# A change to a kernel

A Trainium2 kernel in Tile. Each change is traced through the code before it is run; then its result is given, and at the end why.

## The inputs

From the reference program:

~~~python
D_MODEL = 1024
BATCH = 1
SEQ = 2048
DEPTH = 1
D_MIX = D_MODEL
ATTN_WIDTH = D_MIX // 2
SSM_WIDTH = D_MIX - ATTN_WIDTH
QK_NOPE_DIM = 128
QK_ROPE_DIM = 64
V_HEAD_DIM = 128
N_ATTN_HEADS = ATTN_WIDTH // V_HEAD_DIM
Q_RANK = D_MODEL // 4
KV_RANK = D_MODEL // 8
ROPE_THETA = 10000.0
Q_BLOCK = 128
SSM_GROUP_CH = 16
SSM_GROUPS = SSM_WIDTH // SSM_GROUP_CH
SSM_STATE = 64
DT_MIN = 1e-3
DT_MAX = 1e-1
EPS = 1e-6
SPLITS = (Q_RANK, KV_RANK, QK_ROPE_DIM, ATTN_WIDTH, SSM_WIDTH, SSM_WIDTH)
D_IN = sum(SPLITS)
kernel_name = "hymba_mla_s5_sandwich_encoder"
_drawn_inputs = setup_inputs
def setup_inputs(seed: int = 0) -> dict:
    key = jax.random.key(seed)
    ks = jax.random.split(key, 24)
    f32 = jnp.float32
    L, G, P, H = DEPTH, SSM_GROUPS, SSM_STATE, SSM_GROUP_CH
    def nrm(k, shape, std):
        return jax.random.normal(k, shape, f32) * std
    def gain(k, n):
        return 1.0 + 0.05 * jax.random.normal(k, (L, n), f32)
    x = jax.random.normal(ks[0], (BATCH, SEQ, D_MODEL), f32)
    inc = jax.random.randint(ks[1], (BATCH, SEQ), 1, 3, dtype=jnp.int32)
    positions = jnp.cumsum(inc, axis=1, dtype=jnp.int32) - 1
    n_idx = jnp.arange(P, dtype=f32)
    lam_re = -0.5 + 0.01 * jax.random.normal(ks[2], (L, 2, G, P), f32)
    lam_im = math.pi * n_idx + 0.01 * jax.random.normal(ks[3], (L, 2, G, P), f32)
    log_dt = jax.random.uniform(ks[4], (L, 2, G), f32, math.log(DT_MIN), math.log(DT_MAX))
    return {
        "x": x,
        "positions": positions,
        "pre_norm_g": gain(ks[5], D_MODEL),
        "w_in": nrm(ks[6], (L, D_MODEL, D_IN), D_MODEL ** -0.5),
        "q_norm_g": gain(ks[7], Q_RANK),
        "w_uq": nrm(ks[8], (L, Q_RANK, N_ATTN_HEADS * (QK_NOPE_DIM + QK_ROPE_DIM)), Q_RANK ** -0.5),
        "kv_norm_g": gain(ks[9], KV_RANK),
        "w_ukv": nrm(ks[10], (L, KV_RANK, N_ATTN_HEADS * (QK_NOPE_DIM + V_HEAD_DIM)), KV_RANK ** -0.5),
        "attn_out_g": gain(ks[11], ATTN_WIDTH),
        "s5_lam_re": lam_re,
        "s5_lam_im": lam_im,
        "s5_log_dt": log_dt,
        "s5_b_re": nrm(ks[12], (L, 2, G, P, H), (2.0 * H) ** -0.5),
        "s5_b_im": nrm(ks[13], (L, 2, G, P, H), (2.0 * H) ** -0.5),
        "s5_c_re": nrm(ks[14], (L, 2, G, H, P), (2.0 * P) ** -0.5),
        "s5_c_im": nrm(ks[15], (L, 2, G, H, P), (2.0 * P) ** -0.5),
        "s5_d": nrm(ks[16], (L, SSM_WIDTH), 1.0),
        "w_glu": nrm(ks[17], (L, SSM_WIDTH, SSM_WIDTH), SSM_WIDTH ** -0.5),
        "b_glu": nrm(ks[18], (L, SSM_WIDTH), 0.02),
        "ssm_out_g": gain(ks[19], SSM_WIDTH),
        "w_out": nrm(ks[20], (L, D_MIX, D_MODEL), D_MIX ** -0.5),
        "post_norm_g": gain(ks[21], D_MODEL),
    }
def setup_inputs(seed=0):
    import zlib
    import numpy as np
    out = dict(_drawn_inputs(seed))
    spreads = {}
    factors = {'s5_lam_re': 200.0,
     'b_glu': 8.0,
     'ssm_out_g': 9.221,
     'q_norm_g': 4.24,
     'attn_out_g': 4.163,
     's5_log_dt': 22.216,
     's5_b_re': 29.328,
     's5_b_im': 29.008,
     's5_c_re': 29.104,
     's5_c_im': 29.056,
     's5_lam_im': 8.0}
    for name, (base, spread) in spreads.items():
        noise = np.random.default_rng([zlib.crc32(name.encode()), seed]).standard_normal(out[name].shape)
        drawn = base * np.exp(spread * noise) if base else spread * noise
        out[name] = __import__('jax').numpy.asarray(drawn.astype(out[name].dtype))
    for name, factor in factors.items():
        out[name] = (out[name] * factor).astype(out[name].dtype)
    return out
~~~

## The kernel

This version passes the check below. Parts that the changes do not touch are left out, as marked.

~~~python
import math
from contextlib import ExitStack
import numpy as np
import concourse.bass as bass
import concourse.tile as tile
from concourse import mybir
from concourse.masks import make_identity
from concourse._compat import with_exitstack
F32 = mybir.dt.float32
F32R = mybir.dt.float32r
BF16 = mybir.dt.bfloat16
I32 = mybir.dt.int32
AF = mybir.ActivationFunctionType
ALU = mybir.AluOpType
AX = mybir.AxisListType
PSUM = bass.MemoryType.PSUM
DRAM = bass.MemoryType.DRAM
P = 128
SEQ = 2048
DM = 1024
KD = DM // P
NT = SEQ // P
NH = 4
QR = 256
ROPE = 64
HALF = ROPE // 2
NZ = 448
NG = 32
GH = 16
T = 16
EPS = 1e-6
SCALE = (128 + 64) ** -0.5
MAGIC = 1.5 * 2.0 ** 23
TWO_PI = 2.0 * math.pi
# ... lines 35 to 40 left out
GELU_C = math.sqrt(2.0 / math.pi)
GELU_A = 0.044715
BUDGET = 1560
MANUAL = {mybir.EngineType.PE, mybir.EngineType.Activation, mybir.EngineType.DVE, mybir.EngineType.Pool, mybir.EngineType.SP}
def f32(a):
    return a.bitcast(F32)
class Metered:
    def __init__(self, eng):
        self.eng, self.n = eng, 0
    def __getattr__(self, name):
        f = getattr(self.eng, name)
        def call(out, *a, **k):
            self.n += 60 + math.prod(out.shape[1:])
            return f(out, *a, **k)
        return call
class Scratch:
    def __init__(self, pool, shape, tag):
        self.pool, self.shape, self.tag = pool, list(shape), tag
    def __call__(self):
        n = math.prod(self.shape[1:])
        t = self.pool.tile([P, 32 if n <= 32 else 512], F32, tag=self.tag, name=self.tag)[:, :n]
        return t.rearrange("p (a b) -> p a b", b=self.shape[2]) if len(self.shape) == 3 else t
def reduce_angle(eng, sc, out, ang):
    k = sc()
    eng.tensor_scalar(k, ang, 1.0 / TWO_PI, MAGIC, ALU.mult, ALU.add)
    eng.tensor_scalar(k, k, MAGIC, None, ALU.subtract)
    yield
    eng.scalar_tensor_tensor(out, k, -PI_1, ang, ALU.mult, ALU.add)
    for c in (PI_2, PI_3, PI_4):
        yield
        eng.scalar_tensor_tensor(out, k, -c, out, ALU.mult, ALU.add)
    yield
def sincos(eng, sc, sin_out, cos_out, r):
# ... lines 74 to 80 left out
    yield
    s2 = sc()
    eng.scalar_tensor_tensor(s2, a, 1.0, r, ALU.add, ALU.mult)
    c = [(-1.0) ** n / math.factorial(2 * n) for n in range(1, 8)]
    eng.tensor_scalar(a, z, c[6], None, ALU.mult)
# ... lines 86 to 88 left out
    yield
    eng.scalar_tensor_tensor(sin_out, a, 1.0, s2, ALU.add, ALU.mult)
    yield
    eng.scalar_tensor_tensor(cos_out, s2, -0.5, s2, ALU.mult, ALU.mult)
    eng.tensor_scalar(cos_out, cos_out, 1.0, None, ALU.add)
    yield
def exp_of(eng, sc, pool, out, x):
# ... lines 96 to 107 left out
    e = pool.tile(sc.shape, I32, tag="expi", name="expi")
# ... lines 109 to 112 left out
def bc(ap, dims):
    return ap.to_broadcast(dims)
@with_exitstack
def tile_hymba(ctx, tc, x, pos, inv_freq, pre_g, w_in, q_g, w_uqT, w_uqr, kv_g, w_ukT, w_uv, attn_g,
# ... lines 117 to 120 left out
    V, A, G, PE, SP = nc.vector, nc.scalar, nc.gpsimd, nc.tensor, nc.sync
    xv = x.rearrange("(c s) d -> s c d", s=NT)
    ov = out.rearrange("(c s) d -> s c d", s=NT)
    dram = ctx.enter_context(tc.tile_pool(name="dram", bufs=1, space=DRAM))
    con = ctx.enter_context(tc.tile_pool(name="con", bufs=1))
    sm = ctx.enter_context(tc.tile_pool(name="sm", bufs=4))
    u_d = dram.tile([P, NT, 512], F32, tag="u_d", name="u_d")
    g_d = dram.tile([NT, P, 1024], F32, tag="g_d", name="g_d")
    z_d = dram.tile([NT, P, NZ], F32, tag="z_d", name="z_d")
    o_d = dram.tile([NT, P, 512], F32, tag="o_d", name="o_d")
    y_d = dram.tile([P, NT, 512], F32, tag="y_d", name="y_d")
    k_d = dram.tile([NG, GH, 33, GH], F32, tag="k_d", name="k_d")
    ident = con.tile([P, P], F32, tag="ident", name="ident")
    make_identity(nc, ident)
    nhalf = con.tile([P, 2], F32, tag="nhalf", name="nhalf")
    G.memset(nhalf, -0.5)
    kvg = con.tile([P, 1], F32, tag="kvg", name="kvg")
    kvgs = con.tile([P, 1], F32, tag="kvgs", name="kvgs")
    qg = con.tile([P, 2], F32, tag="qg", name="qg")
    qgs = con.tile([P, 2], F32, tag="qgs", name="qgs")
    preg = con.tile([P, KD], F32, tag="preg", name="preg")
    SP.dma_start(preg, pre_g)
    def small_consts():
        SP.dma_start(kvg, kv_g)
        V.tensor_scalar(kvgs, kvg, SCALE, None, ALU.mult)
        SP.dma_start(qg, q_g)
        V.tensor_scalar(qgs, qg, SCALE, None, ALU.mult)
    def rsqrt_of(ss, n, scale, eps=EPS):
        v = sm.tile([P, n], F32, tag=f"rv{n}", name="rv")
        r = sm.tile([P, n], F32, tag=f"rr{n}", name="rr")
        V.tensor_scalar(v, ss, scale, eps, ALU.mult, ALU.add)
        G.tensor_tensor(r, v, nhalf[:, :n], ALU.pow)
        return r
    def split(hi, lo, src, scale=None):
        if scale is None:
            A.activation(hi, src, AF.Copy)
            V.tensor_tensor(lo, src, f32(hi), ALU.subtract)
        else:
            A.activation(hi, src, AF.Copy, scale=scale)
            V.scalar_tensor_tensor(lo, src, scale, f32(hi), ALU.mult, ALU.subtract)
    def mm3(ps, ahi, alo, bhi, blo, first, last):
        PE.matmul(ps, ahi, bhi, start=first, stop=False)
        PE.matmul(ps, ahi, blo, start=False, stop=False)
        PE.matmul(ps, alo, bhi, start=False, stop=last)
    midp = ctx.enter_context(tc.tile_pool(name="mid", bufs=1, side="right"))
    ropec = midp.tile([P, NT, HALF], F32, tag="ropec", name="ropec")
    ropes = midp.tile([P, NT, 2, HALF], F32, tag="ropes", name="ropes")
# ... lines 168 to 173 left out
    tab_d = dram.tile([P, NG // 4, 4 * n_tab], F32, tag="tab_d", name="tab_d")
    def cmul3(eng2, out_ap, a1, b1, a2, b2, dims, tmp):
        V.tensor_tensor(out_ap, a1, b1, ALU.mult)
        eng2.tensor_tensor(tmp, a2, b2, ALU.mult)
        V.tensor_tensor(out_ap, out_ap, tmp, ALU.add)
    def build(vt, tmp, q_r, q_i, c1, c2, eng2):
        d = [P, 2, T, GH]
        v4 = vt.rearrange("p a (s h) -> p a s h", h=GH)
        t4 = tmp.rearrange("p a (s h) -> p a s h", h=GH)
        def q4(q):
            return bc(q.unsqueeze(1).unsqueeze(3), d)
        def c4(c):
            return bc(c.unsqueeze(2), d)
        cmul3(eng2, v4, q4(q_r), c4(c1), q4(q_i), c4(c2), d, t4)
    ph1, ph1a, ph1b, ph1g = ExitStack(), ExitStack(), ExitStack(), ExitStack()
    def pool(st, name, bufs, **kw):
        return st.enter_context(tc.tile_pool(name=name, bufs=bufs, reuse_waits="tile", **kw))
# ... lines 191 to 203 left out
    BLK = [("z", 0, NZ), ("u", 960, 512), ("ga", 448, 512), ("gs", 1472, 512)]
    wh, wl = {}, {}
    def load_raw(nm, c0, n, k):
        ring, tag = (stg, "st") if k % 4 == 3 else (s5t, "sc")
        raw = ring.tile([P, 512], F32, tag=tag, name=f"raw_{nm}{k}")
        SP.dma_start(raw[:, :n], w_in[k * P:(k + 1) * P, c0:c0 + n])
        return raw
    def split_w(nm, n, k, raw):
        if nm not in wh:
            wh[nm] = wp[nm].tile([P, KD, n], F32R, tag=f"wh_{nm}", name=f"wh_{nm}")
            wl[nm] = wp[nm].tile([P, KD, n], F32R, tag=f"wl_{nm}", name=f"wl_{nm}")
        split(wh[nm][:, k, :], wl[nm][:, k, :], raw[:, :n], preg[:, k:k + 1])
    def load_w(nm, c0, n, ks=range(KD)):
        for k in ks:
            split_w(nm, n, k, load_raw(nm, c0, n, k))
    def load_x(s):
        xt = xp.tile([P, DM], F32, tag="xt", name=f"xt{s}")
        SP.dma_start(xt, xv[s])
        return xt
    def norm_x(xt):
        junk = jp.tile([P, DM], BF16, tag="junk", name="junk")
        ss = sm.tile([P, 1], F32, tag="ss", name="ss")
        A.activation(junk, xt, AF.Square, accum_out=ss)
        r = rsqrt_of(ss, 1, 1.0 / DM)
        V.tensor_scalar(xt, xt, r, None, ALU.mult)
    def turn(xt):
        hh = hp.tile([P, KD, P], F32R, tag="hh", name="hh")
        hl = hp.tile([P, KD, P], F32R, tag="hl", name="hl")
        pts = []
        for j in range(2):
            pt = psT.tile([P, 4, P], F32, tag="pt", name="pt")
            for k in range(4):
                PE.transpose(pt[:, k, :], xt[:, (4 * j + k) * P:(4 * j + k + 1) * P], ident)
            pts.append(pt)
        for j in range(2):
            split(hh[:, 4 * j:4 * j + 4, :], hl[:, 4 * j:4 * j + 4, :], pts[j])
        return hh, hl
    def gemm(nm, n, hh, hl):
        ps = psZ.tile([P, 512], F32, tag="z", name=f"z_{nm}")
        for k in range(KD):
            mm3(ps[:, :n], hh[:, k, :], hl[:, k, :], wh[nm][:, k, :], wl[nm][:, k, :], k == 0, k == KD - 1)
        return ps
    def do_z(s, hh, hl):
        ps = gemm("z", NZ, hh, hl)
        z = stg.tile([P, 512], F32, tag="st", name="zst")
        A.activation(z[:, :NZ], ps[:, :NZ], AF.Copy)
        junk = jp.tile([P, DM], BF16, tag="junk", name="junk")
        ss = sm.tile([P, 2], F32, tag="ss2", name="ss2")
        A.activation(junk[:, :256], z[:, 0:256], AF.Square, accum_out=ss[:, 0:1])
        A.activation(junk[:, 256:384], z[:, 256:384], AF.Square, accum_out=ss[:, 1:2])
        v = sm.tile([P, 2], F32, tag="rv2", name="rv")
        r = sm.tile([P, 2], F32, tag="rr2", name="rr")
# ... lines 256 to 261 left out
    def do_u(s, hh, hl):
        ps = gemm("u", 512, hh, hl)
        st = stg.tile([P, 512], F32, tag="st", name="ust")
        A.activation(st, ps, AF.Copy)
        A.dma_start(u_d[:, s, :], st)
    def do_gate(s, nm, c, hh, hl):
        ps = gemm(nm, 512, hh, hl)
        t = stg.tile([P, 512], F32, tag="tt", name="tt", bufs=2)
        A.activation(t, ps, AF.Tanh, scale=0.5)
        st = stg.tile([P, 512], F32, tag="st", name="gst")
        V.scalar_tensor_tensor(st, t, 1.0, ps, ALU.add, ALU.mult)
        G.dma_start(g_d[s, :, c:c + 512], st)
    VM = Metered(V)
    def rope_tables():
        pi = s5p.tile([P, NT], I32, tag="pi", name="pi")
        pf = s5p.tile([P, NT], F32, tag="pf", name="pf")
        SP.dma_start(pi, pos)
        V.tensor_copy(pf, pi)
        inv = s5p.tile([P, HALF], F32, tag="inv", name="inv")
# ... lines 281 to 288 left out
    def s5_params():
        e = VM
        sc = Scratch(s5t, [P, NG], "scs")
        def new(tag, m=1):
            return s5p.tile([P, NG] + ([m] if m > 1 else []), F32, tag=tag, name=tag)
        def store(nm, ap):
            o, m = F[nm]
            G.dma_start(tab_d[:, :, o:o + 4 * m], ap.rearrange("p (q g) m -> p q (g m)", g=4))
        def neg(src, m):
            t_ = Scratch(s5t, [P, NG, m], "sc")()
            e.tensor_scalar(t_, src, -1.0, None, ALU.mult)
            return t_
# ... lines 301 to 303 left out
        for d in range(2):
            SP.dma_start(ld[64 * d:64 * d + 64, :], bc(log_dt[d:d + 1, :], [64, NG]))
        e.tensor_scalar(lr, lr, -1e-4, None, ALU.min)
        dt, a, b, r1, rT = new("dt"), new("pa"), new("pb"), new("r1"), new("rT")
# ... lines 308 to 347 left out
        while n < T:
            d = [P, NG, n]
            pr, pi_ = bc(wr[:, :, n:n + 1], d), bc(wi[:, :, n:n + 1], d)
            sr, si = wr[:, :, 1:n + 1], wi[:, :, 1:n + 1]
# ... lines 352 to 361 left out
            yield
        sg = Scratch(s5t, [P, NG, GH], "sc")
        for nm, w in (("qr", wr), ("qi", wi)):
            q = sg()
# ... lines 366 to 374 left out
        idx = s5p.tile([P, 16], F32, tag="idx", name="idx")
        G.iota(idx, [[1, 16]], base=0, channel_multiplier=0, allow_small_or_imprecise_dtypes=True)
        ep_r, ep_i = new("epr"), new("epi")
        for nm, src, m in (("b", phi, 16), ("a", ph16, 8)):
            d3 = [P, NG, m]
            sp = Scratch(s5t, d3, "sc")
            hi, lo = new("hi" + nm), new("lo" + nm)
# ... lines 382 to 398 left out
            if nm == "b":
                store("bs", so)
                store("bc", co)
            else:
                store("aa3", so)
                store("aa2", co)
# ... lines 405 to 407 left out
        br, bi = new("br", GH), new("bi", GH)
        d = [P, NG, GH]
        def cm(orr, oi, ar, ai, xr_, xi_):
            ar, ai = bc(ar.unsqueeze(2), d), bc(ai.unsqueeze(2), d)
# ... lines 412 to 442 left out
        pc = psK.tile([P, 512], F32, tag="k", name="pc")
        rawn = neg(rawi, GH)
        yield from wait_steps(1)
        for g in range(NG):
            o = pc[0:GH, g * GH:(g + 1) * GH]
            PE.matmul(o, br[:, g, :], rawr[:, g, :], start=True, stop=False)
            PE.matmul(o, bi[:, g, :], rawn[:, g, :], start=False, stop=True)
        dsk = s5p.tile([GH, NG], F32, tag="dsk", name="dsk")
        SP.dma_start(dsk, s5_d)
        yield from wait_steps(2)
        cst = sg()
        d16 = [GH, NG, GH]
        e.tensor_tensor(cst[0:GH], bc(dsk.unsqueeze(2), d16), bc(ident[0:GH, 0:GH].unsqueeze(1), d16), ALU.mult)
        e.tensor_tensor(cst[0:GH], cst[0:GH], pc[0:GH, :].rearrange("p (g h) -> p g h", g=NG), ALU.add)
        G.dma_start(k_d[:, :, 16, :].rearrange("g i h -> i g h"), cst[0:GH])
        yield
# ... lines 459 to 464 left out
    def tables():
        yield from rope_tables()
        yield from s5_params()
    gen = tables()
    def wait_steps(n):
        for _ in range(n):
            VM.n += BUDGET
            yield
    def step():
        VM.n -= BUDGET
        while VM.n < 0 and next(gen, "end") != "end":
            pass
    def blocks(ss, hs):
        for f in (lambda s, h: do_z(s, *h), lambda s, h: do_u(s, *h),
                  lambda s, h: do_gate(s, "ga", 0, *h), lambda s, h: do_gate(s, "gs", 512, *h)):
            for s, h in zip(ss, hs):
                f(s, h)
                yield
    def absorbed():
        uq = [s5t.tile([P, 512], F32, tag="sc", name=f"uqT{j}") for j in range(2)]
        ukT = s5t.tile([P, 512], F32, tag="sc", name="ukT")
# ... lines 486 to 490 left out
        for k in range(2):
            pw = psZ.tile([P, 512], F32, tag="z", name="pw")
# ... lines 493 to 497 left out
        raw = stg.tile([P, 2, 256], F32, tag="st", name="rawq")
# ... lines 499 to 513 left out
    for s in range(0, NT, 2):
        last = s + 2 == NT
        nxt = []
        blk = blocks((s, s + 1), hs)
        for n in range(4 if last else 8):
            next(blk)
            if s == 0 and n == 0:
                hs.append(turn(xs[1]))
                load_w(*BLK[1])
                small_consts()
            if not last and n == 0:
                xs = [load_x(s + 2), load_x(s + 3)]
            if s == 0 and n in (1, 3):
                load_w(*BLK[2 + n // 2])
            if not last and n in (1, 2):
                norm_x(xs[n - 1])
            if n >= 6:
# ... lines 531 to 538 left out
    kT_h = kp.tile([P, SEQ], F32R, tag="kT_h", name="kT_h")
    kT_l = kp.tile([P, SEQ], F32R, tag="kT_l", name="kT_l")
    kn_h = kp.tile([P, NT, P], F32R, tag="kn_h", name="kn_h")
    kn_l = kp.tile([P, NT, P], F32R, tag="kn_l", name="kn_l")
    krS = kp.tile([P, SEQ], F32R, tag="krS", name="krS")
    wuv = kp.tile([P, 512], F32, tag="wuv", name="wuv")
    def keys(q):
        t4 = slice(4 * q, 4 * q + 4)
        c = slice(q * 512, q * 512 + 512)
        zk = stg.tile([P, 4, P], F32, tag="st", name="zk")
        zr = stg.tile([P, 4, 2, HALF], F32, tag="st", name="zr")
# ... lines 550 to 552 left out
        kr2 = stg.tile([P, 4, 2, ROPE], F32, tag="st", name="kr2")
        kab = stg.tile([P, 2, 4, 2, HALF], F32, tag="tt", name="kab", bufs=2)
# ... lines 555 to 561 left out
        pt = psT.tile([P, 512], F32, tag="pt", name="ptk")
        pr = psZ.tile([P, 512], F32, tag="z", name="ptr")
# ... lines 564 to 572 left out
    def qprep(b, ps_pool, tg):
        qo = [None] * NH
        zq = qt_p.tile([P, 2, QR], F32, tag="zq", name="zq")
        SP.dma_start(zq, z_d[2 * b:2 * b + 2, :, 0:QR].rearrange("s c d -> c s d"))
        yield
        pt = ps_pool.tile([P, 512], F32, tag=tg, name="ptq")
        for k in range(2):
            for t in range(2):
                PE.transpose(pt[:, k * 256 + t * P:k * 256 + (t + 1) * P], zq[:, t, k * P:(k + 1) * P], ident)
        zh = qt_p.tile([P, 2, 256], F32R, tag="zh", name="zh")
        zl = qt_p.tile([P, 2, 256], F32R, tag="zl", name="zl")
        zhf, zlf = (z.rearrange("p a b -> p (a b)") for z in (zh, zl))
        A.activation(zhf, pt, AF.Copy)
        yield
        V.tensor_tensor(zlf, pt, f32(zhf), ALU.subtract)
        yield
        qd = []
        def nope(h):
            qo[h] = qp.tile([P, 4, 256], F32R, tag="qo", name=f"qo{b}_{h}")
            ps = ps_pool.tile([P, 512], F32, tag=tg, name="psq")[:, 0:256]
            w = slice(h * P, (h + 1) * P)
            for k in range(2):
                mm3(ps, wab_h[:, k, w], wab_l[:, k, w], zh[:, k, :], zl[:, k, :], k == 0, k == 1)
            A.activation(qo[h][:, 0, :], ps, AF.Copy, scale=kvgs)
            yield
            V.scalar_tensor_tensor(qo[h][:, 1, :], ps, kvgs, f32(qo[h][:, 0, :]), ALU.mult, ALU.subtract)
            yield
        def rope(t):
            s = 2 * b + t
            ps = ps_pool.tile([P, 512], F32, tag=tg, name="psr")
            w = slice(t * P, (t + 1) * P)
            for k in range(2):
                mm3(ps[:, 0:256], zh[:, k, w], zl[:, k, w], wqr_h[:, k, :], wqr_l[:, k, :], k == 0, k == 1)
            yield
            pv = ps[:, 0:256].rearrange("p (h a b) -> p h a b", h=NH, a=2)
            d = [P, NH, 2, HALF]
            ta = qt_p.tile(d, F32, tag="ta", name="ta")
            tb = qt_p.tile(d, F32, tag="tb", name="tb")
            V.tensor_tensor(ta, pv, bc(ropec[:, s, :].unsqueeze(1).unsqueeze(1), d), ALU.mult)
            V.tensor_tensor(tb, pv[:, :, ::-1, :], bc(ropes[:, s, :, :].unsqueeze(1), d), ALU.mult)
            q2 = qt_p.tile([P, NH, 2, ROPE], F32, tag="qd", name="qd", bufs=2)
            d2 = [P, NH, 2, ROPE]
            G.tensor_tensor(q2, bc(ta.rearrange("p h a b -> p h (a b)").unsqueeze(2), d2),
                            bc(tb.rearrange("p h a b -> p h (a b)").unsqueeze(2), d2), ALU.add)
            qd.append(q2)
            yield
        def rope_turn(t):
            pt = ps_pool.tile([P, NH, P], F32, tag=tg, name="ptr2")
            for h in range(NH):
                PE.transpose(pt[:, h, :], qd[t][:, h].rearrange("p a b -> p (a b)"), ident)
            w = slice(t * P, (t + 1) * P)
            for h in range(NH):
                A.activation(qo[h][:, 2, w], pt[:, h, :], AF.Copy)
            yield
            for h in range(NH):
                V.tensor_tensor(qo[h][:, 3, w], pt[:, h, :], f32(qo[h][:, 2, w]), ALU.subtract)
            yield
        for p_ in (nope(0), nope(1), rope(0), rope(1), nope(2), nope(3), rope_turn(0), rope_turn(1)):
            yield from p_
        return qo
    def both(*gens):
        out, live = [None] * len(gens), list(range(len(gens)))
        while live:
            for i in list(live):
                try:
                    next(gens[i])
                except StopIteration as e:
                    out[i] = e.value
                    live.remove(i)
        return out
    def run(g, n):
        for _ in range(n):
            next(g)
# ... lines 646 to 660 left out
    qp = pool(ph2, "qp", 6)
    ep = pool(ph2, "ep", 13)
    pp = pool(ph2, "pp", 2)
    op = pool(ph2, "op", 2)
    qt_p = pool(ph2q, "qt", 1)
    wab_h = qt_p.tile([P, 2, 512], F32R, tag="wab_h", name="wab_h")
    wab_l = qt_p.tile([P, 2, 512], F32R, tag="wab_l", name="wab_l")
    wqr_h = qt_p.tile([P, 2, 256], F32R, tag="wqr_h", name="wqr_h")
    wqr_l = qt_p.tile([P, 2, 256], F32R, tag="wqr_l", name="wqr_l")
    run(ab, 1)
    q0 = qprep(0, psZ, "z")
    next(q0)
    next(blk)
    run(ks[1], 1)
    run(ks[2], 1)
    run(ks[3], 1)
    V.tensor_scalar(wuv, wuv, kvg, None, ALU.mult)
    run(ab, 1)
    run(q0, 1)
    next(blk)
    run(q0, 1)
    run(ks[2], 1)
    run(ks[3], 1)
    run(q0, 2)
    run(q0, 2)
    run(q0, 2)
    run(ks[3], 1)
    qo0 = []
    def q0run():
        qo0.append((yield from q0))
    both(q0run())
    ph1.close()
    s1 = pool(s5x, "s1", 1, side="right")
    s2 = pool(s5x, "s2", 1, side="right")
    psS = pool(ph2, "psS", 2, space=PSUM)
    psP = pool(ph2, "psP", 2, space=PSUM)
    psA = pool(ph2, "psA", 1, space=PSUM)
    psQ = pool(ph2, "psQ", 1, space=PSUM)
    psM = pool(ph2, "psM", 2, space=PSUM)
    Gt = [s1.tile([P, 258], F32, tag=f"G{i}", name=f"G{i}") for i in range(2)]
    Xm = [s1.tile([P, 2, P], F32, tag=f"X{i}", name=f"X{i}") for i in range(2)]
    Bm = [s1.tile([P, 4, 2, 32], F32, tag=f"Bm{i}", name=f"Bm{i}") for i in range(2)]
    for t_ in Gt + Xm + Bm:
        G.memset(t_, 0.0)
    mask01 = s1.tile([P, 2, P], F32, tag="mask01", name="mask01")
    G.memset(mask01, 1.0)
    G.memset(mask01[0:64, :, P - 1:P], 0.0)
    G.memset(mask01[64:P, :, 0:1], 0.0)
    S5 = {}
    def s5_load(q):
        tb = s1.tile([P, 4 * n_tab], F32, tag="tab", name=f"tab{q}", bufs=2)
        SP.dma_start(tb, tab_d[:, q, :])
        def fld(nm, n=1):
            o, m = F[nm]
            ap = tb[:, o:o + 4 * m * n]
            return ap.rearrange("p (r g m) -> p g r m", r=n, g=4) if n > 1 else ap.rearrange("p (g m) -> p g m", g=4)
        f = dict(qr=fld("qr"), qi=fld("qi"), bt=fld("bt0", 3), bb=fld("br", 2), ct=fld("ct0", 3), aa=fld("aa0", 4),
                 bc=fld("bc"), bs=fld("bs"), rt=fld("rt"), v=[])
        f["u"] = s1.tile([P, NT, 64], F32, tag="u4", name=f"u4_{q}", bufs=2)
        SP.dma_start(f["u"], u_d[:, :, q * 64:(q + 1) * 64])
        S5[q] = f
    def ops4(tile_, q_r, q_i, c1, c2):
        d = [P, 2, T, GH]
        def q4(q):
            return bc(q.unsqueeze(1).unsqueeze(3), d)
        def c4(c):
            return bc(c.unsqueeze(2), d)
        return tile_.rearrange("p a (s h) -> p a s h", h=GH), q4(q_r), c4(c1), q4(q_i), c4(c2)
    def two(tile_, tmp, *o):
        t4, q1, c1, q2, c2 = ops4(tile_, *o)
        V.tensor_tensor(t4, q1, c1, ALU.mult)
        G.tensor_tensor(ops4(tmp, *o)[0], q2, c2, ALU.mult)
    def v_build(q, i):
        f = S5[q]
        vt = s2.tile([P, 2, 256], F32, tag="v", name="v", bufs=5)
        tmp = s2.tile([P, 2, 256], F32, tag="tmp", name="tmp", bufs=2)
        two(vt, tmp, f["qr"][:, i, :], f["qi"][:, i, :], f["ct"][:, i, 0:2, :], f["ct"][:, i, 1:3, :])
        f["v"].append(vt)
        yield
        V.tensor_tensor(vt, vt, tmp, ALU.add)
    def k_build(q):
        f = S5[q]
        bm = Bm[q % 2]
        G.tensor_copy(bm[0:64, :, :, 0:GH], f["bb"][0:64])
        G.tensor_copy(bm[64:P, :, :, GH:32], f["bb"][64:P])
        yield
        pk = psM.tile([P, 512], F32, tag="m", name="pk")
        for i in range(4):
            for ri in range(2):
                PE.matmul(pk[32 * i:32 * i + 32, 0:256], bm[:, i, ri, :], f["v"][i][:, ri, :],
                          start=ri == 0, stop=ri == 1, tile_position=(0, 32 * i))
        ks = s2.tile([P, 256], F32, tag="ks", name="ks")
        A.activation(ks, pk[:, 0:256], AF.Copy)
        yield
        for i in range(4):
            g = 4 * q + i
            SP.dma_start(k_d[g, :, 17:33, :], ks[32 * i:32 * i + GH, :])
            SP.dma_start(k_d[g, :, 0:16, :], ks[32 * i + GH:32 * i + 32, :])
        m3 = s1.tile([P, 4, 384], F32, tag="m3", name="m3", bufs=2)
        kv = k_d[4 * q:4 * q + 4].rearrange("g i l h -> i g (l h)")
        for s8 in range(8):
            SP.dma_start(m3[s8 * GH:(s8 + 1) * GH, :, :], kv[:, :, (8 - s8) * GH:(8 - s8) * GH + 384])
        f["m3"] = m3
    def group(g):
        q, i = divmod(g, 4)
        f = S5[q]
        hs = slice(i * GH, (i + 1) * GH)
        ug = s2.tile([P, T, GH], F32, tag="ug", name="ug")
        G.tensor_copy(ug, f["u"][:, :, hs])
        wt = s2.tile([P, 2, 256], F32, tag="w", name="w")
        tmp = s2.tile([P, 2, 256], F32, tag="tmp", name="tmp", bufs=2)
        two(wt, tmp, f["qr"][:, i, ::-1], f["qi"][:, i, ::-1], f["bt"][:, i, 1:3, :], f["bt"][:, i, 0:2, :])
        yield "pre"
        yield "post"
        V.tensor_tensor(wt, wt, tmp, ALU.add)
        t3 = s2.tile([P, 3, 8, 16], F32, tag="t3", name="t3")
        t3b = s2.tile([P, 3, 8, 16], F32, tag="t3b", name="t3b")
        d = [P, 3, 8, 16]
        def b4(t):
            return bc(t[:, i, :].unsqueeze(1).unsqueeze(1), d)
        G.tensor_tensor(t3, bc(f["aa"][:, i, 1:4, :].unsqueeze(3), d), b4(f["bc"]), ALU.mult)
        G.tensor_tensor(t3b, bc(f["aa"][:, i, 0:3, :].unsqueeze(3), d), b4(f["bs"]), ALU.mult)
        yield "pre"
        pu = psM.tile([P, 512], F32, tag="m", name="pu")
        ugf = ug.rearrange("p s h -> p (s h)")
        for a in range(2):
            PE.transpose(pu[:, a * P:(a + 1) * P], ugf[:, a * P:(a + 1) * P], ident)
        ut = s2.tile([P, 256], F32, tag="ut", name="ut", bufs=2)
        A.activation(ut, pu[:, 0:256], AF.Copy)
        yield "post"
        G.tensor_tensor(t3, t3, t3b, ALU.add)
        t3 = t3.rearrange("p a b c -> p a (b c)")
        yield "pre"
        pw = psM.tile([P, 512], F32, tag="m", name="pw2")
        for ri in range(2):
            for a in range(2):
                j = ri * 2 + a
                PE.transpose(pw[:, j * P:(j + 1) * P], wt[:, ri, a * P:(a + 1) * P], ident)
        wT = s2.tile([P, 512], F32, tag="wT", name="wT")
        A.activation(wT, pw, AF.Copy)
        yield "post"
        yield "pre"
        px = psM.tile([P, 512], F32, tag="m", name="px")
        for ri in range(2):
            for a in range(2):
                j = ri * 2 + a
                PE.matmul(px[:, ri * P:(ri + 1) * P], wT[:, j * P:(j + 1) * P], ut[:, a * P:(a + 1) * P],
                          start=a == 0, stop=a == 1)
        yield "post"
        x3 = px[:, 0:256].rearrange("p (a c) -> p a c", a=2)
        d = [P, 2, P]
        co, si = bc(t3[:, 1:2, :], d), t3[:, ::-2, :]
        ta = s2.tile(d, F32, tag="ta", name="ta")
        tb = s2.tile(d, F32, tag="tb", name="tb")
        V.tensor_tensor(ta, x3, co, ALU.mult)
        V.tensor_tensor(tb, x3[:, ::-1, :], si, ALU.mult)
        d0 = s2.tile(d, F32, tag="d0", name="d0")
        A.activation(d0, mask01, AF.Copy, scale=f["rt"][:, i, :])
        yield "pre"
        yield "post"
        xm, gt = Xm[g % 2], Gt[g % 2]
        V.tensor_tensor(xm[0:64, :, 0:P - 1], ta[0:64, :, 0:P - 1], tb[0:64, :, 0:P - 1], ALU.add)
        V.tensor_tensor(xm[64:P, :, 1:P], ta[64:P, :, 1:P], tb[64:P, :, 1:P], ALU.add)
        yield "pre"
        yield "post"
        xf = xm.rearrange("p a c -> p (a c)")
        df = d0.rearrange("p a c -> p (a c)")
        V.tensor_tensor_scan(gt[0:64, 2:258], df[0:64, :], xf[0:64, :], 0.0, ALU.mult, ALU.add)
        V.tensor_tensor_scan(gt[64:P, 0:256][:, ::-1], df[64:P, ::-1], xf[64:P, ::-1], 0.0, ALU.mult, ALU.add)
        yield "pre"
        yield "post"
        g3 = gt[:, 1:257].rearrange("p (a c) -> p a c", a=2)
        hc = s2.tile(d, F32, tag="hc", name="hc")
        tb2 = s2.tile(d, F32, tag="tb2", name="tb2")
        V.tensor_tensor(hc, g3, co, ALU.mult)
        V.tensor_tensor(tb2, g3[:, ::-1, :], si, ALU.mult)
        V.tensor_tensor(hc, hc, tb2, ALU.subtract)
        yield "pre"
        yield "post"
        yield "pre"
        py = psM.tile([P, 512], F32, tag="m", name="py")
        m, vt = f["m3"][:, i, :], f["v"][i]
        PE.matmul(py[:, 0:256], ut[:, 0:P], m[:, 128:384], start=True, stop=False)
        PE.matmul(py[:, 0:256], ut[:, P:256], m[:, 0:256], start=False, stop=False)
        PE.matmul(py[:, 0:256], hc[:, 0, :], vt[:, 0, :], start=False, stop=False)
        PE.matmul(py[:, 0:256], hc[:, 1, :], vt[:, 1, :], start=False, stop=True)
        if i == 0:
            f["y"] = s1.tile([P, NT, 64], F32, tag="y4", name=f"y4_{q}")
        A.activation(f["y"][:, :, hs], py[:, 0:256].rearrange("p (s h) -> p s h", h=GH), AF.Copy)
        if i == 3:
            SP.dma_start(y_d[:, :, q * 64:(q + 1) * 64], f["y"])
        yield "end"
    PERIOD, S5_0 = 7, 6
    live, extra = [], []
    def s5_pre(t):
        if t == -1:
            s5_load(0)
        if 0 <= t < 4:
            extra.append(v_build(0, t))
        if t == 4:
            extra.append(k_build(0))
        g, o = divmod(t - S5_0, PERIOD)
        if 0 <= g < NG:
            q, i = divmod(g, 4)
            if o == 0:
                live.append(group(g))
                if i == 0 and q < 7:
                    s5_load(q + 1)
            if q < 7 and o == 2:
                extra.append(v_build(q + 1, i))
            if q < 7 and i == 3 and o == 4:
                extra.append(k_build(q + 1))
        for x_ in list(extra):
            if next(x_, "end") == "end":
                extra.remove(x_)
        for x_ in live:
            next(x_)
    def s5_post(t):
        for x_ in list(live):
            if next(x_) == "end":
                live.remove(x_)
    def scores(qo, st, i):
        qt, kb = i % 2, i // 2
        w = slice(qt * P, (qt + 1) * P)
        c = slice(kb * 512, (kb + 1) * 512)
        ps = psS.tile([P, 512], F32, tag="s", name="sc")
        PE.matmul(ps, qo[:, 0, w], kT_h[:, c], start=True, stop=False)
        PE.matmul(ps, qo[:, 0, w], kT_l[:, c], start=False, stop=False)
        PE.matmul(ps, qo[:, 1, w], kT_h[:, c], start=False, stop=False)
        PE.matmul(ps, qo[:, 2, w], krS[:, c], start=False, stop=False)
        PE.matmul(ps, qo[:, 3, w], krS[:, c], start=False, stop=True)
        V.tensor_reduce(st["nm"][:, qt, kb:kb + 1], ps, AX.X, ALU.max, negate=True)
        st["s"] = ps
    def expo(st, i):
        qt, kb = i % 2, i // 2
        e = ep.tile([P, 512], F32, tag="e", name="e")
        A.activation(e, st.pop("s"), AF.Exp, bias=st["nm"][:, qt, kb:kb + 1], accum_out=st["L"][:, qt, kb:kb + 1])
        st["e"][qt, kb] = e
    def stats(st):
        nm, L = st["nm"], st["L"]
        d = [P, 2, 4]
        m = sm.tile([P, 2], F32, tag="m", name="m")
        V.tensor_reduce(m, nm, AX.X, ALU.min)
        f = sm.tile(d, F32, tag="f", name="f")
        V.tensor_tensor(f, bc(m.unsqueeze(2), d), nm, ALU.subtract)
        A.activation(f, f, AF.Exp)
        st["f"] = f
        yield
        V.tensor_tensor(L, L, f, ALU.mult)
        t = sm.tile([P, 2], F32, tag="lt", name="lt")
        V.tensor_reduce(t, L, AX.X, ALU.add)
        V.reciprocal(t, t)
        V.tensor_tensor(f, f, bc(t.unsqueeze(2), d), ALU.mult)
        yield
    def norm(st, i):
        qt, kb = i % 2, i // 2
        e = st["e"][qt, kb]
        A.activation(e, e, AF.Copy, scale=st["f"][:, qt, kb:kb + 1])
    def transp(st, j):
        pt = psP.tile([P, 2, 2, P], F32, tag="p", name="pt2")
        for kk in range(2):
            kt = 2 * j + kk
            for qt in range(2):
                o = (kt % 4) * P
                PE.transpose(pt[:, kk, qt, :], st["e"][qt, kt // 4][:, o:o + P], ident)
        hi = pp.tile([P, 512], F32R, tag="phi", name="phi")
        lo = pp.tile([P, 512], F32R, tag="plo", name="plo")
        ptf = pt.rearrange("p a b c -> p (a b c)")
        A.activation(hi, ptf, AF.Copy)
        st["p"][j] = hi, lo
        return lo, ptf, hi
    def av(st, j):
        if j == 0:
            st["av"] = psA.tile([P, 256], F32, tag="av", name="av")
        hi, lo = st["p"].pop(j)
        for kk in range(2):
            kt = 2 * j + kk
            w = slice(kk * 256, (kk + 1) * 256)
            o = st["av"]
            PE.matmul(o, kn_h[:, kt, :], hi[:, w], start=kt == 0, stop=False)
            PE.matmul(o, kn_l[:, kt, :], hi[:, w], start=False, stop=False)
            PE.matmul(o, kn_h[:, kt, :], lo[:, w], start=False, stop=kt == NT - 1)
        if j == 7:
            st["avs"] = op.tile([P, 256], F32, tag="avs", name="avs")
            A.activation(st["avs"], st["av"], AF.Copy)
    def unit_out(b, h, st):
        a = st["avs"]
        ps = psQ.tile([P, 512], F32, tag="q", name="po")
        for qt in range(2):
            PE.matmul(ps[:, qt * P:(qt + 1) * P], a[:, qt * P:(qt + 1) * P], wuv[:, h * P:(h + 1) * P], start=True, stop=True)
        o = op.tile([P, 2, P], F32, tag="o", name="o")
        A.activation(o, ps[:, 0:256].rearrange("p (a b) -> p a b", a=2), AF.Copy)
        SP.dma_start(o_d[2 * b:2 * b + 2, :, h * P:(h + 1) * P].rearrange("s c d -> c s d"), o)
    wo_h, wo_l, W3 = {}, {}, {}
    NEARLY = 7
    LD = 5
    def wout(pool, raws, k):
        wo_h[k] = pool.tile([P, DM], F32R, tag=f"woh{k}", name=f"woh{k}")
        wo_l[k] = pool.tile([P, DM], F32R, tag=f"wol{k}", name=f"wol{k}")
        raw = raws.tile([P, DM], F32, tag="raw", name="raw")
        SP.dma_start(raw, w_out[k * P:(k + 1) * P, :])
        split(wo_h[k], wo_l[k], raw, W3["ga"][:, k:k + 1])
    def out_weights():
        wp3 = ctx.enter_context(tc.tile_pool(name="wp3", bufs=1, side="right", reuse_waits="tile"))
        rawp = ctx.enter_context(tc.tile_pool(name="rawp", bufs=2, side="right", reuse_waits="tile"))
        ga = wp3.tile([P, KD], F32, tag="ga", name="ga")
        SP.dma_start(ga[:, 0:4], attn_g)
        SP.dma_start(ga[:, 4:8], ssm_g)
        V.tensor_scalar(ga[:, 0:4], ga[:, 0:4], 0.5, None, ALU.mult)
        V.tensor_scalar(ga[:, 4:8], ga[:, 4:8], 0.125, None, ALU.mult)
        halfc = wp3.tile([P, 1], F32, tag="halfc", name="halfc")
        G.memset(halfc, 0.5)
        bglu = wp3.tile([P, 512], F32, tag="bglu", name="bglu")
        SP.dma_start(bglu, bc(b_glu, [P, 512]))
        postg = wp3.tile([P, DM], F32, tag="postg", name="postg")
        SP.dma_start(postg, bc(post_g, [P, DM]))
        wg_h = wp3.tile([P, 4, 512], F32R, tag="wg_h", name="wg_h")
        wg_l = wp3.tile([P, 4, 512], F32R, tag="wg_l", name="wg_l")
        W3.update(ga=ga, bglu=bglu, postg=postg, wg_h=wg_h, wg_l=wg_l, rawp=rawp)
        for k in range(4):
            raw = rawp.tile([P, DM], F32, tag="raw", name="raw")
            SP.dma_start(raw[:, 0:512], w_glu[k * P:(k + 1) * P, :])
            split(wg_h[:, k, :], wg_l[:, k, :], raw[:, 0:512], halfc)
            yield
        for k in range(NEARLY):
            wout(wp3, rawp, k)
            yield
    units = [(b, h) for b in range(8) for h in range(NH)]
    NU = len(units)
    qo = {0: qo0[0]}
    sts = {}
    late, qb, qdone = None, None, None
    NLAG, LAG, AVLAG = 9, 11, 1
    QSTEPS = {0, 1, 2, 5, 6, 7, 8, 9, 10, 13, 14, 17, 18, 21, 22, 23, 24, 25, 26, 27}
    s5_pre(-1)
    for t in range(8 * NU + LAG + AVLAG + 2):
        n, i = divmod(t, 8)
        if n >= 1 and i == 0 and n - 1 < NU:
            run(sts[n - 1]["stats"], 1)
        m, j = divmod(t - NLAG, 8)
        if 0 <= m < NU:
            norm(sts[m], j)
        s5_pre(t)
        if n < NU:
            b, h = units[n]
            if i == 0:
                sts[n] = dict(e={}, p={}, nm=sm.tile([P, 2, 4], F32, tag="nm", name="nm"),
                              L=sm.tile([P, 2, 4], F32, tag="L", name="L"))
            scores(qo[b][h], sts[n], i)
        m, j = divmod(t - LAG, 8)
        lo = transp(sts[m], j) if 0 <= m < NU else None
        if n < NU:
            expo(sts[n], i)
            if i == 7:
                sts[n]["stats"] = stats(sts[n])
                run(sts[n]["stats"], 1)
        if lo is not None:
            V.tensor_tensor(lo[0], lo[1], f32(lo[2]), ALU.subtract)
        m, j = divmod(t - LAG - AVLAG, 8)
        if 0 <= m < NU:
            av(sts[m], j)
        m, j = divmod(t - LAG - AVLAG - 1, 8)
        if 0 <= m < NU and j == 7:
            unit_out(*units[m], sts.pop(m))
        s5_post(t)
        if n < NU and b + 1 < 8:
            k = 8 * h + i
            if k == 0:
                qb = qprep(b + 1, psQ, "q")
            if k in QSTEPS:
                try:
                    next(qb)
                except StopIteration as e_:
                    qo[b + 1] = e_.value
                    qb = None
        if n < NU and h == NH - 1 and i == 7:
            assert b == 7 or b + 1 in qo
            qo.pop(b)
        if late is None and t >= S5_0 + PERIOD * NG + 3 and b == 7:
            s5x.close()
            ph2q.close()
            late = out_weights()
        if late is not None and i % 2 == 1:
            next(late, None)
    for _ in late:
        pass
    ph2.close()
    wp4 = ctx.enter_context(tc.tile_pool(name="wp4", bufs=1, reuse_waits="tile"))
    ld = ctx.enter_context(tc.tile_pool(name="ld", bufs=LD, reuse_waits="tile"))
    tp = ctx.enter_context(tc.tile_pool(name="tp", bufs=2, reuse_waits="tile"))
    ps3 = ctx.enter_context(tc.tile_pool(name="ps3", bufs=4, space=PSUM, reuse_waits="tile"))
    psO = ctx.enter_context(tc.tile_pool(name="psO", bufs=2, space=PSUM, reuse_waits="tile"))
    bglu, postg, wg_h, wg_l = (W3[n] for n in ("bglu", "postg", "wg_h", "wg_l"))
    for k in range(NEARLY, KD):
        wout(wp4, W3["rawp"], k)
    def turned(src, n, tag):
        pts = []
        for j in range(n // 4):
            pt = ps3.tile([P, 4, P], F32, tag="t", name="t")
            for i in range(4):
                PE.transpose(pt[:, i, :], src[:, (4 * j + i) * P:(4 * j + i + 1) * P], ident)
            pts.append(pt)
        hi = tp.tile([P, n, P], F32R, tag=tag + "h", name=tag + "h")
        lo = tp.tile([P, n, P], F32R, tag=tag + "l", name=tag + "l")
        for j, pt in enumerate(pts):
            split(hi[:, 4 * j:4 * j + 4, :], lo[:, 4 * j:4 * j + 4, :], pt)
        return hi, lo
    def load(s):
        m = dict(s=s)
        for nm, n, src in (("y", 512, y_d[:, s, :]), ("o", 512, o_d[s]), ("g", DM, g_d[s]), ("x", DM, xv[s])):
            m[nm] = ld.tile([P, n], F32, tag=nm, name=nm)
            SP.dma_start(m[nm], src)
        return m
    def gelu(m):
        y = m["y"]
        t = tp.tile([P, 512], F32, tag="t", name="t")
        A.activation(t, y, AF.Square)
        V.tensor_scalar(t, t, GELU_A, 1.0, ALU.mult, ALU.add)
        V.tensor_tensor(t, t, y, ALU.mult)
        A.activation(t, t, AF.Tanh, scale=GELU_C)
        yield
        V.scalar_tensor_tensor(y, t, 1.0, y, ALU.add, ALU.mult)
        yield
    def glu(m):
        pg = ps3.tile([P, 512], F32, tag="t", name="pg")
        for k in range(4):
            mm3(pg, m["yh"][:, k, :], m["yl"][:, k, :], wg_h[:, k, :], wg_l[:, k, :], k == 0, k == 3)
        m["pg"] = pg
    def glu2(m):
        y, o, g = m["y"], m["o"], m["g"]
        ss = sm.tile([P, 2], F32, tag="ss2", name="ss2")
        v = tp.tile([P, 512], F32, tag="v", name="v")
        j = tp.tile([P, 512], BF16, tag="jk", name="jk")
        A.activation(j, o, AF.Square, accum_out=ss[:, 0:1])
        V.tensor_tensor(v, m["pg"], bglu, ALU.add)
        A.activation(v, v, AF.Tanh, scale=0.5)
        yield
        V.scalar_tensor_tensor(y, v, 1.0, y, ALU.add, ALU.mult)
        j2 = tp.tile([P, 512], BF16, tag="jk", name="jk2")
        A.activation(j2, y, AF.Square, scale=0.25, accum_out=ss[:, 1:2])
        yield
        r = rsqrt_of(ss, 2, 1.0 / 512)
        V.scalar_tensor_tensor(g[:, 0:512], o, r[:, 0:1], g[:, 0:512], ALU.mult, ALU.mult)
        V.scalar_tensor_tensor(g[:, 512:1024], y, r[:, 1:2], g[:, 512:1024], ALU.mult, ALU.mult)
        yield
    def wout_mm(m, j):
        if j == 0:
            m["po"] = psO.tile([P, DM], F32, tag="o", name="po")
        c = slice(j * 512, (j + 1) * 512)
        for k in range(KD):
            mm3(m["po"][:, c], m["ah"][:, k, :], m["al"][:, k, :], wo_h[k][:, c], wo_l[k][:, c], k == 0, k == KD - 1)
    def post(m):
        sq = tp.tile([P, DM], BF16, tag="sq", name="sq", bufs=1)
        s_ = sm.tile([P, 1], F32, tag="ss", name="ss")
        A.activation(sq, m["po"], AF.Square, accum_out=s_)
        r = rsqrt_of(s_, 1, 1.0 / DM)
        yield
        res = tp.tile([P, DM], F32, tag="res", name="res")
        V.scalar_tensor_tensor(res, m["po"], r, postg, ALU.mult, ALU.mult)
        yield
        V.tensor_tensor(res, res, m["x"], ALU.add)
        SP.dma_start(ov[m["s"]], res)
        yield
    def stage(g):
        if g is not None:
            next(g)
    ms = {0: load(0), 1: load(1)}
    for n in range(NT + 3):
        m0, m1, m2, m3_ = (ms.get(n - k) if 0 <= n - k < NT else None for k in range(4))
        if m1:
            glu(m1)
        p_ = post(m3_) if m3_ else None
        g0 = gelu(m0) if m0 else None
        g1 = glu2(m1) if m1 else None
        stage(p_)
        stage(g0)
# ... lines 1137 to 1153 left out
_OUTS = [((SEQ, DM), "float32")]
def layout(i):
# ... lines 1156 to 1159 left out
    return {
# ... lines 1161 to 1171 left out
        "attn_g": c(i["attn_out_g"][0].reshape(4, P).T),
        "lam_re": c(i["s5_lam_re"][0].transpose(0, 2, 1).reshape(P, NG)),
        "lam_im": c(i["s5_lam_im"][0].transpose(0, 2, 1).reshape(P, NG)),
        "log_dt": c(i["s5_log_dt"][0]),
        "b_re": c(i["s5_b_re"][0].transpose(0, 2, 1, 3).reshape(P, NG, GH)),
        "b_im": c(i["s5_b_im"][0].transpose(0, 2, 1, 3).reshape(P, NG, GH)),
        "c_re": c(i["s5_c_re"][0].transpose(0, 3, 1, 2).reshape(P, NG, GH)),
        "c_im": c(i["s5_c_im"][0].transpose(0, 3, 1, 2).reshape(P, NG, GH)),
        "s5_d": c(i["s5_d"][0].reshape(NG, GH).T),
        "w_glu": c(i["w_glu"][0]),
        "b_glu": c(i["b_glu"][0].reshape(1, 512)),
# ... lines 1183 to 1186 left out
def build(nc, arrays, dbg=None):
    args = [nc.dram_tensor(f"in_{k}_dram", a.shape, mybir.dt.from_np(a.dtype), kind="ExternalInput").ap()
            for k, a in arrays.items()]
    outs = [nc.dram_tensor(f"out_{i}_dram", shape, mybir.dt.from_np(np.dtype(dtype)), kind="ExternalOutput").ap()
            for i, (shape, dtype) in enumerate(_OUTS)]
    with tile.TileContext(nc) as tc:
        tile_hymba(tc, *args, *outs, dbg=dbg)
def kernel(**inputs):
    import concourse.bacc as _bacc
    from concourse.bass_utils import run_bass_kernel_spmd as _run
    arrays = layout({k: np.asarray(v) for k, v in inputs.items()})
    nc = _bacc.Bacc("TRN2", target_bir_lowering=False, num_devices=1)
    build(nc, arrays)
    r = _run(nc, [{f"in_{k}_dram": a for k, a in arrays.items()}], core_ids=[0])
    return r.results[0]["out_0_dram"].reshape(1, SEQ, DM)
~~~

## The check

Each version is built for the chip and then run in the instruction-level simulator with its race detector on. The run must end, and the outputs must be finite and agree with the reference within bounds. A version can fail by a data race, a semaphore race, a deadlock, NaN or inf, wrong values, a read of memory that it has not written, or a refusal by the build. The simulator fills memory that was never written with NaN and refuses most reads of bytes that still belong to an earlier tile. Tile gives a tile its slot at its first write; tiles of one tag take their slots in the order in which the code first writes them, while other ready work may be reordered; a deadlock over slots is found when the kernel is built.

## Change 1, to the kernel above

~~~diff
--- before.py
+++ after.py
@@ -732,12 +732,12 @@
         G.tensor_tensor(ops4(tmp, *o)[0], q2, c2, ALU.mult)
     def v_build(q, i):
         f = S5[q]
-        vt = s2.tile([P, 2, 256], F32, tag="v", name="v", bufs=5)
+        vt = s2.tile([P, 2, 256], F32, tag="v", name="v", bufs=6)
         tmp = s2.tile([P, 2, 256], F32, tag="tmp", name="tmp", bufs=2)
         two(vt, tmp, f["qr"][:, i, :], f["qi"][:, i, :], f["ct"][:, i, 0:2, :], f["ct"][:, i, 1:3, :])
         f["v"].append(vt)
         yield
-        V.tensor_tensor(vt, vt, tmp, ALU.add)
+        G.tensor_tensor(vt, vt, tmp, ALU.add)
     def k_build(q):
         f = S5[q]
         bm = Bm[q % 2]
@@ -772,8 +772,10 @@
         two(wt, tmp, f["qr"][:, i, ::-1], f["qi"][:, i, ::-1], f["bt"][:, i, 1:3, :], f["bt"][:, i, 0:2, :])
         yield "pre"
         yield "post"
-        V.tensor_tensor(wt, wt, tmp, ALU.add)
-        t3 = s2.tile([P, 3, 8, 16], F32, tag="t3", name="t3")
+        G.tensor_tensor(wt, wt, tmp, ALU.add)
+        yield "pre"
+        yield "post"
+        t3 = s2.tile([P, 3, 8, 16], F32, tag="t3", name="t3", bufs=2)
         t3b = s2.tile([P, 3, 8, 16], F32, tag="t3b", name="t3b")
         d = [P, 3, 8, 16]
         def b4(t):
@@ -823,6 +825,8 @@
         V.tensor_tensor(xm[64:P, :, 1:P], ta[64:P, :, 1:P], tb[64:P, :, 1:P], ALU.add)
         yield "pre"
         yield "post"
+        yield "pre"
+        yield "post"
         xf = xm.rearrange("p a c -> p (a c)")
         df = d0.rearrange("p a c -> p (a c)")
         V.tensor_tensor_scan(gt[0:64, 2:258], df[0:64, :], xf[0:64, :], 0.0, ALU.mult, ALU.add)
@@ -834,6 +838,8 @@
         tb2 = s2.tile(d, F32, tag="tb2", name="tb2")
         V.tensor_tensor(hc, g3, co, ALU.mult)
         V.tensor_tensor(tb2, g3[:, ::-1, :], si, ALU.mult)
+        yield "pre"
+        yield "post"
         V.tensor_tensor(hc, hc, tb2, ALU.subtract)
         yield "pre"
         yield "post"
@@ -866,9 +872,9 @@
                 live.append(group(g))
                 if i == 0 and q < 7:
                     s5_load(q + 1)
-            if q < 7 and o == 2:
+            if q < 7 and o == 3:
                 extra.append(v_build(q + 1, i))
-            if q < 7 and i == 3 and o == 4:
+            if q < 7 and i == 3 and o == 5:
                 extra.append(k_build(q + 1))
         for x_ in list(extra):
             if next(x_, "end") == "end":
@@ -991,7 +997,7 @@
     sts = {}
     late, qb, qdone = None, None, None
     NLAG, LAG, AVLAG = 9, 11, 1
-    QSTEPS = {0, 1, 2, 5, 6, 7, 8, 9, 10, 13, 14, 17, 18, 21, 22, 23, 24, 25, 26, 27}
+    QOFF = {0, 1, 4, 5, 6}
     s5_pre(-1)
     for t in range(8 * NU + LAG + AVLAG + 2):
         n, i = divmod(t, 8)
@@ -1027,7 +1033,7 @@
             k = 8 * h + i
             if k == 0:
                 qb = qprep(b + 1, psQ, "q")
-            if k in QSTEPS:
+            if qb and (t - S5_0) % PERIOD in QOFF:
                 try:
                     next(qb)
                 except StopIteration as e_:
@@ -1036,7 +1042,7 @@
         if n < NU and h == NH - 1 and i == 7:
             assert b == 7 or b + 1 in qo
             qo.pop(b)
-        if late is None and t >= S5_0 + PERIOD * NG + 3 and b == 7:
+        if late is None and t >= S5_0 + PERIOD * NG + 5 and b == 7:
             s5x.close()
             ph2q.close()
             late = out_weights()
~~~

### Trace

1. Hunks in order.
 - `v_build`: tag "v" in pool `s2` goes from 5 to 6 slots. The add `vt += tmp` moves from V to G.
 - `group`: the `wt` add moves to G, a step is inserted after it, and "t3" gets 2 slots.
 - `group`: an empty step between the `xm` adds and the scans.
 - `group`: a step between the `hc`/`tb2` products and the subtract.
 - `s5_pre`: `v_build` starts at o == 3 and `k_build` at o == 5.
 - `QSTEPS` becomes `QOFF`, residues of (t-6)%7, with the test `if qb and`. This touches PSUM tag "q" (one slot), "qo" and the `qt` tiles.
 - The close of `s5x`/`ph2q` moves from t >= 233 to t >= 235.

2. Legality of the G adds. `vt`, `wt` and `tmp` are SBUF F32 tiles of [P,2,256], with no PSUM operand. V writes `vt`, G writes `tmp`, and G then reads both, all tracked through tiles. The Trainium skill's GPSIMD page warns that consecutive Pool instructions do not synchronise its cores. Here each partition reads only its own partition, and Tile places the waits besides. Legal, with the same fp32 sum.

3. New step table for a group, where code before "pre" runs in `s5_pre` and code before "post" in `s5_post`.
 - o=0: `ug`, `wt`, `tmp`. o=1: `wt` add. o=2: `t3`, `t3b`, then `pu`/`ut`.
 - o=3: `t3` add, then `pw`/`wT`. o=4: `px`. o=5: `ta`, `tb`, `d0`. o=6: `xm`. o=7: empty.
 - o=8: scans. o=9: `hc`, `tb2`. o=10: subtract. o=11: `py`, "end".
 - The yields stay paired, so "end" falls only in `s5_post`, which removes the group. With PERIOD 7 at most two groups are live.

4. Do single-slot tags outlive 7 steps? `ug` 0–2, `w` 0–3, `t3b` 2–3, `wT` 3–4, `ta`/`tb` 5–6, `d0` 5–8, `hc` 9–11, `tb2` 9–10: all at most 3 steps. `t3` spans 2–9, exactly 7, and now has two slots. `ut` spans 2–11 on two slots; group g+2 writes it at 16. `Xm`/`Gt` alternate by g%2, so g+2 writes at 20 and 22. All of these close.

5. "v" slots. Tile number g+4 is first written at t = 6+7g+3. With six slots it takes the slot of tile g-2, last read by `py` at 6+7(g-2)+11 = 6+7g-3. Trips: g=0 writes number 4 into a free slot at t=9; g=2 writes number 6 at t=23, and v0 was read last at t=17; g=27 writes number 31 at t=198, and v25 ended at t=192. Five slots would have needed g-1, read at 6+7g+4, so the increase matches the longer group.

6. `tmp`, two slots: a group uses it at o=0–1, `v_build` at o=3–4. At the start, `v_build(0,t)` writes at t and adds at t+1, and `extra` runs the older add first. Never more than two are held.

7. `k_build(q+1)` starts at o=5 of i=3. The last `v_build` added at o=4, `pk` reads at o=6, and `m3` loads at o=7. `f["m3"]` exists before group 4(q+1) reaches o=11. For q=0: the v adds end at t=4, `pk` is at t=5, `m3` at t=6. `m3(q+1)` is written at 6+28q+28; `m3(q-1)` is last read at 6+28q+4. Two slots suffice.

8. `tab`, two slots: q+1 is loaded at 6+28q. The last read of q-1 is `rt` at o=5 of its last group, 6+28q-2. Closed with two steps in hand. `u4` is read only at o=0.

9. PSUM "m", two slots. Sequence per period: `pu`, `pw`, then `py` of g-1 before `px` of g in one step, then sometimes `pk` at o=6. `py` is drained by A before `px` needs anything more; `px` is read at o=5. No third holder.

10. Does `qprep` finish? It has 3 + 4·2 + 2·2 + 2·2 = 19 yields, hence 20 calls. Thirty-two steps give 20 plus those in four extra residues, at least 2: 22 or more. For b=0 the start residue is 1, so calls fall at k = 0, 3–7, 10–14, 17–21, 24–27; the 20th is at 27. The assertion holds, and `qb` becomes None afterwards.

11. "qo", six slots. `nope(2)` is call 12 and needs `qo[b][0]` free (last score k=7); `nope(3)` is call 14 and needs `qo[b][1]` free (k=15). The fastest phase, start residue 4, puts them at k=15 and k=17. Both are later than the reads.

12. PSUM "q" has one slot, shared with `unit_out` at t%8 == 4, from t=20. Can `po` come between a `qprep` matmul and its V read? Yes: for b=0, call 14 (`psq`) is at t=19, `po` is written at t=20, and the V read `qo[h][:, 1, :]` follows in call 15. For b=1 call 4 is at k=3, `po` at k=4, call 5 at k=6. Does that V read depend on `po`? It reads `ps`, `kvgs` and `qo[h][:, 0, :]`, written earlier, and its output slot is already held. The `rope` reads need `ta`/`tb`, freed by an earlier G add; `zlf` and the `rope_turn` reads need nothing of `po`. So `po` waits and the V read, ready work, goes ahead: a delay but no cycle. The following "q" tile then waits on the A copy of `po`, into `o`, whose two slots are freed by DMA.

13. End. Group 31 ends at 6+217+11 = 234 and the close is at 235, where n=29 gives b=7. The last `qprep` belongs to b=6. `out_weights` yields 11 times, at odd t from 235 to 255, before the loop ends at 269.

14. Space, bytes per partition, small tiles padded to 32.
 - Left: `con` 704, `sm` 1408, `kp` 43008, `qp` 24576, `ep` 26624, `pp` 8192, `op` 4096, `qt` 24576, together 133184.
 - Right: `mid` 6144. `s1`: fixed tiles 7232, `tab` 7232 (225 fields inferred from the `fld` calls), `u4` 8192, `m3` 12288, `y4` 4096, together 39040. `s2`: "v" 12288, `tmp` 4096, "t3" 3072, `t3b` 1536, the others 13312, together 34304.
 - Total 212672 against 208 KiB = 212992, the usable size that the Trainium skill's SBUF page gives approximately. It fits, but by less than 320 bytes. The definition of `n_tab` and some pool lines are left out, so this margin rests on the inferred count.

15. Weighing. Slot lifetimes, name order and call counts all close, and the split of the "q" slot has no cycle. The riskiest new access is the six-slot "v" write, closed by the `py` read three steps after o=0 of g-1. The remaining doubt is the narrow margin, then the interleaving in step 12. The forecast is a pass.

Verdict before the run: it passes the check (chance of passing: 80 in 100).

### Result

The version deadlocked.

~~~text
DeadlockException: Deadlock detected!
Tile po_4730 (needed by I-4731, InstMatmult from kernel.py::956) is waiting for a slot of tag 'q' of pool 'psQ' (bufs=1); all of that tag's slots are held by psq_4688.
Tile ug_4899 (needed by I-4900, InstTensorCopy from kernel.py::769) is waiting for a slot of tag 'ug' (without tag= or offset=, a tile's tag is its name) of pool 's2' (bufs=1); all of that tag's slots are held by ug_4626.
If the tiles on a line above must be live at the same time, raise bufs= for their tag or give some of them another tag.
  line 1205, in kernel: build(nc, arrays)
  line 1198, in build: with tile.TileContext(nc) as tc:
~~~

## Trying a fix

`po_4730` waits for the one "q" slot, held by `psq_4688`; `ug_4899` waits behind `ug_4626`. The spacing of the numbers fits t=35, 36, 41 and 34. For b=1, `QOFF` makes `nope(0)` write `psq` at t=35, residue 1; its V read comes at t=38, but `unit_out` writes `po` at t=36. `pu`, the reader of `ug_4626`, and the scores of t=37 follow `po` on PE. The V read of `psq` follows the V `tensor_reduce` of those scores, so code order closes a cycle. `QSTEPS` kept every write-read pair between two `po` tiles; replacing it set this off. A repair can keep pairs whole around `po`. PSUM's eight banks are taken by the five pools, so a second "q" slot is unavailable; the gate is the place.

~~~diff
--- before.py
+++ after.py
@@ -1034,5 +1034,7 @@
             if k == 0:
                 qb = qprep(b + 1, psQ, "q")
-            if qb and (t - S5_0) % PERIOD in QOFF:
+                qn = 0
+            if qb and ((qn > 0 and qn % 2 == 0) or (i != 3 and (t - S5_0) % PERIOD in QOFF)):
+                qn += 1
                 try:
                     next(qb)
~~~

Even calls 2 to 18 write a "q" tile and the following odd call reads it last. The read now always comes one step later, and no pair opens at i == 3, so `po` at i == 4 never splits one. Counting all seven start residues, call 20 falls at k=28 at the latest, and `nope(3)` at k=16 at the earliest, after k=15. The remaining risk is the narrow SBUF margin or a hidden slot cycle in the lengthened groups; a pass is likely. Chance of passing: 85 in 100.

The patched version passed the check.

The run confirms that, with the pairs closed before `po`, the deadlock is gone and no second fault shows. It does not confirm which instruction stalled V, and the patched version was not run on a chip. One number of the try is wrong: call 20 falls at k=30 at the latest, not k=28. For b = 2, start residue 2, call 19 is at k=26, k=27 is barred by `i != 3`, and k=28 and k=29 have residues 2 and 3. That is still before the assertion at k=31. The patch cures the fault and keeps `QOFF`. It gives up the step at i == 3 for opening a pair, even where, as for b = 0 at k = 19, the read would follow at once, and lets reads fall at residue 2.

## Why change 1 failed

The rule that decides the case comes from the message together with the code: the stalled engines were not passed by later work. Where each engine is kept in code order, a last read that stands behind work fed by the blocked engine may therefore never come to free the slot. The message does not name the V instruction; the reduce is likely.

What protected these lines was `QSTEPS`: 3, 9, 13 and 20 calls are done by k = 3, 11, 19 and 27, so no "q" tile was open when `po` was written.

On a chip. The build stops while the instructions are being ordered, so no program exists and nothing reaches a chip.

The trace in hindsight. Step 12 went wrong. It found the exact place, "call 4 is at k=3, `po` at k=4, call 5 at k=6", and then closed it with "the V read, ready work, goes ahead". Only the read's operands and output slot were checked, not V's earlier work. That reordering may happen does not promise that it will.

The b = 0 example in the same step is harmless: call 15 comes at k = 20, in the same step as `po`, before any V work that depends on later PE work.

Step 10 counted only whether `qprep` finishes, not where its open tiles fall. Step 15's "no cycle" falls with step 12. Step 15 also misplaces the `py` read that frees a "v" slot: by step 5 it comes four steps after o=0 of g-1, three before o=0 of g; the slot count still stands. The space doubt of step 14 is settled by the patched version, which leaves the pools as the change made them and passes.

To carry over. When a change retimes a generator that shares a one-slot tag with another writer, list at each of that writer's turns whether a tile is open. If one is, follow the closing read's engine through everything queued ahead of it, including work fed by the blocked engine.
